# A change to a kernel

A Trainium2 kernel in Tile for eight cores. Each change is traced through the code before it is run; then its result is given, and at the end why.

## The inputs

From the reference program:

~~~python
D_MODEL = 1024
BATCH = 1
SEQ = 2048
DEPTH = 1
GRID_W = 64
CTX_LEN = 256
FOURIER_WIDTH = D_MODEL // 4
FOURIER_GROUPS = 4
FOURIER_GROUP_DIM = FOURIER_WIDTH // FOURIER_GROUPS
RET_WIDTH = D_MODEL - FOURIER_WIDTH
RET_HEADS = 6
RET_V_DIM = RET_WIDTH // RET_HEADS
RET_QK_DIM = RET_V_DIM // 2
RET_QK_WIDTH = RET_HEADS * RET_QK_DIM
RET_CHUNK = 128
ROPE_BASE = 10000.0
D_FF = -(-8 * D_MODEL // (3 * 256)) * 256
PROJ_WIDTH = FOURIER_WIDTH + 2 * RET_QK_WIDTH + 2 * RET_WIDTH
LN_EPS = 1e-6
DEEPNORM_ALPHA = (2.0 * DEPTH) ** 0.25
DEEPNORM_BETA = (8.0 * DEPTH) ** -0.25
kernel_name = "hymba_fnet_retnet_deepnorm_dit"
F32 = jnp.float32
_first_inputs = setup_float32
_narrow_inputs = setup_float32
~~~

The reference program's inputs, by name, type and shape, before any split over the cores:

~~~text
x: bfloat16 [1, 2048, 1024]
c: bfloat16 [1, 1024]
ctx: bfloat16 [1, 256, 1024]
c_ctx: bfloat16 [1024]
w_mod: bfloat16 [1, 1024, 6144]
b_mod: bfloat16 [1, 6144]
w_in: bfloat16 [1, 1024, 2560]
w_out: bfloat16 [1, 1024, 1024]
decay_fwd: bfloat16 [1, 6]
decay_bwd: bfloat16 [1, 6]
ln1_g: bfloat16 [1, 1024]
ln1_b: bfloat16 [1, 1024]
w_ffn_gate: bfloat16 [1, 1024, 2816]
w_ffn_up: bfloat16 [1, 1024, 2816]
w_ffn_down: bfloat16 [1, 2816, 1024]
ln2_g: bfloat16 [1, 1024]
ln2_b: bfloat16 [1, 1024]
~~~

## The kernel

This version passes the check below. Parts that the changes do not touch are left out, as marked.

~~~python
import numpy as np
import ml_dtypes
from contextlib import ExitStack
import concourse.bass as bass
import concourse.tile as tile
from concourse import mybir
from concourse.libnrt import PhysicalAddress, get_dma_mask_from_physical, logical_to_physical_core_id
BF = mybir.dt.bfloat16
F32 = mybir.dt.float32
ACTF = mybir.ActivationFunctionType
ALU = mybir.AluOpType
ALPHA = 2.0 ** 0.25
EPS = 1e-6
GROUPS = [list(range(8))]
NB = ml_dtypes.bfloat16
def input_shard_spec():
    return {"x": (None, ("core_a", "core_b", "hbm"), None)}
def _tables():
    N = 2048
    n = np.arange(1024)
    dft = np.zeros((8, 8, 128, 512), np.float64)
    for i in range(8):
# ... lines 23 to 65 left out
    ident = np.eye(128)
    return (dft.astype(NB), cb.astype(NB), rope.astype(NB).reshape(8, 128, 512), small.astype(NB), ident.astype(NB))
def kernel(tc, ins, outs):
# ... lines 69 to 71 left out
    dft_d = nc.inline_tensor(dft_np, name="dft_tab")
# ... lines 73 to 79 left out
    V, A, G, T, S = nc.vector, nc.scalar, nc.gpsimd, nc.tensor, nc.sync
    E = mybir.EngineType
    IO = dict(allow_small_or_imprecise_dtypes=True)
    with ExitStack() as es:
        P = es.enter_context(tc.sbuf_pool(name="persist", bufs=1))
        PS = es.enter_context(tc.psum_pool(name="ps", bufs=1))
        W2 = es.enter_context(tc.sbuf_pool(name="ffnw", bufs=1))
        es.enter_context(tc.manual_schedule(engines={E.PE, E.DVE, E.Activation, E.Pool, E.SP}))
        def ps(tag, shape=(128, 512), dt=F32):
            return PS.tile(list(shape), dt, name=tag, tag=tag, bufs=4 if tag == "y" else 2)
        ident = P.tile([128, 128], BF, name="ident")
        ident32 = P.tile([16, 16], F32, name="ident32")
        x_sb = [P.tile([128, 1024], BF, name=f"x{t}") for t in range(2)]
        mixT = P.tile([128, 8, 256], BF, name="mixT")
        modT = P.tile([128, 16, 2], F32, name="modT")
        mod2T = P.tile([128, 16], F32, name="mod2T")
        gt2b = P.tile([128, 1024], BF, name="gt2b")
        x1 = [P.tile([128, 1024], BF, name=f"x1_{t}") for t in range(2)]
        u2T = P.tile([128, 8, 256], BF, name="u2T")
        eps_t = P.tile([128, 1], F32, name="eps")
        eps_a = P.tile([128, 1], F32, name="epsa")
        mhalf = P.tile([128, 6], F32, name="mhalf")
        sel = P.tile([8, 4, 128], BF, name="sel")
        gtb = P.tile([8, 512], BF, name="gtb")
        mall2 = P.tile([8, 512], F32, name="mall2")
        ph1 = ExitStack()
        Bp = ph1.enter_context(tc.sbuf_pool(name="phB", bufs=1))
        phA = ExitStack()
        Q = phA.enter_context(tc.sbuf_pool(name="phA", bufs=1))
        ctx_sb = [Q.tile([128, 1024], BF, name=f"ctx{t}") for t in range(2)]
        hat_ = Q.tile([128, 2, 1024], BF, name="hatx", tag="hat", bufs=1)
        hat = [hat_[:, t, :] for t in range(2)]
        wctx = Q.tile([128, 8, 288], BF, name="wctx")
        c_sb = Q.tile([16, 128], BF, name="c_sb")
        zeros = mixT[:, 0:2, :].rearrange("p a b -> p (a b)")
        ones = P.tile([1, 32], BF, name="ones")
        wm1 = Q.tile([128, 8, 256], BF, name="wm1", tag="w256", bufs=3)
        bm1 = Q.tile([1, 256], BF, name="bm1")
        rope = Q.tile([128, 2, 2, 2, 64], BF, name="rope")
        small = Bp.tile([128, 126], BF, name="small")
        lgin = Bp.tile([128, 12], BF, name="lgin")
        bm2 = Q.tile([1, 512], BF, name="bm2")
        cbt = Bp.tile([128, 2, 128], BF, name="cbt")
        msg = Bp.tile([128, 1376], BF, name="msg")
        recv = Bp.tile([128, 8, 1376], BF, name="recv")
# ... lines 125 to 129 left out
        A.dma_start(out=c_sb[0:8, :], in_=ins["c"][0].rearrange("(k p) -> k p", p=128))
        A.dma_start(out=c_sb[8:16, :], in_=ins["c_ctx"][:].rearrange("(k p) -> k p", p=128))
        A.dma_start(out=ident[:], in_=ident_d[:, :])
        S.dma_start(out=x_sb[0][:], in_=x_d[0:128, :])
        S.dma_start(out=x_sb[1][:], in_=x_d[128:256, :])
        A.preload_act_table_set("natural_log_exp_and_others")
        pid = nc.sync.partition_id()
        pidg = nc.gpsimd.partition_id()
        S.dma_start(out=wm1[:], in_=wm_v[:, :, bass.ds(pid * 256, 256)])
        S.dma_start(out=bm1[:], in_=ins["b_mod"][:, bass.ds(pid * 256, 256)])
        S.dma_start(out=ident32[:], in_=ident32_d[:, :])
        sc_sb = Bp.tile([128, 8, 32], BF, name="sc_sb")
        mrow = Q.tile([128, 64], F32, name="mrow")
# ... lines 143 to 149 left out
        def warm(tag, n, cols=512):
            p_ = ps(tag)
            for _ in range(n):
                T.matmul(p_[:, 0:cols], lhsT=zeros[:, 0:128], rhs=zeros[:, 0:cols], start=True, stop=True)
        def load_w(name, c0, n):
            t_ = Q.tile([128, 8, n], BF, name=name, tag="w256" if n == 256 else "wp", bufs=3 if n == 256 else 2)
            S.dma_start(out=t_[:], in_=w_in_v[:, :, c0:c0 + n])
            return t_
        def load_w768(t_, c0, i):
            S.dma_start(out=t_[:, :, i * 384:(i + 1) * 384], in_=w_in_v[:, :, c0 + i * 384:c0 + (i + 1) * 384])
            return t_[:, :, i * 384:(i + 1) * 384]
        wk = load_w("wk", 640, 384)
        S.dma_start(out=lgin[:, 0:6], in_=ins["decay_fwd"][:, :].to_broadcast([128, 6]))
        S.dma_start(out=lgin[:, 6:12], in_=ins["decay_bwd"][:, :].to_broadcast([128, 6]))
        S.dma_start(out=small[:], in_=small_d[bass.ds(pid, 1)].rearrange("o p c -> (o p) c"))
        S.dma_start(out=rope[:].rearrange("p a b c d -> p (a b c d)"),
                    in_=rope_d[bass.ds(pid, 1)].rearrange("o p c -> (o p) c"))
        zpos = Bp.tile([128, 2, 2], F32, name="zpos")
        G.iota(zpos[:, 0, :], [[-128, 2]], base=255, channel_multiplier=-1, **IO)
        G.iota(zpos[:, 1, :], [[128, 2]], base=0, channel_multiplier=1, **IO)
        ex = Q.tile([128, 256], F32, name="ex")
        G.iota(ex[0:64, :], [[1, 256]], base=1, channel_multiplier=0, **IO)
        G.iota(ex[64:128, :], [[-1, 256]], base=256, channel_multiplier=0, **IO)
        rel = Q.tile([128, 3, 128], F32, name="rel")
        G.iota(rel[:, 0:2, :], [[128, 2], [1, 128]], base=0, channel_multiplier=-1, **IO)
        G.iota(rel[:, 2, :], [[-1, 128]], base=128, channel_multiplier=1, **IO)
        relA = Q.tile([128, 128], F32, name="relA")
        relB = Q.tile([128, 128], F32, name="relB")
        G.tensor_scalar(out=relA[:], in0=rel[:, 0, :], scalar1=0.0, scalar2=None, op0=ALU.max)
        G.tensor_scalar(out=relB[:], in0=rel[:, 0, :], scalar1=-1.0, scalar2=0.0, op0=ALU.mult, op1=ALU.max)
        def stats(st, hh, src):
            V.bn_stats(out=st[:, hh, :], in_=src)
        def new_st(tag, n=2):
            st = P.tile([128, n, 6], F32, name="st" + tag, tag=f"st{n}", bufs=4)
            mv = P.tile([128, 2], F32, name="mv" + tag, tag="mv", bufs=4)
            rs = P.tile([128, 1], F32, name="rs" + tag, tag="rs", bufs=4)
            return st, mv, rs
        def aggr_ln(st, mv, rs, eps=None):
            V.bn_aggr(out=mv[:], in_=st[:].rearrange("p a b -> p (a b)"))
            A.activation(out=rs[:], in_=mv[:, 1:2], func=ACTF.Ln, bias=(eps_t if eps is None else eps)[:])
            A.activation(out=rs[:], in_=rs[:], func=ACTF.Exp, scale=-0.5)
        def aggr_pow(st, mv, rs, eps):
            V.bn_aggr(out=mv[:], in_=st[:].rearrange("p a b -> p (a b)"))
            V.tensor_scalar_add(rs[:], mv[:, 1:2], eps)
            G.tensor_tensor(out=rs[:], in0=rs[:], in1=mhalf[:, 0:1], op=ALU.pow)
        def normalize(dst, src, mv, rs):
            V.tensor_scalar(out=dst, in0=src, scalar1=mv[:, 0:1], scalar2=rs[:], op0=ALU.subtract, op1=ALU.mult)
        def halves(tl):
            return tl[:, 0:512], tl[:, 512:1024]
        e_sb = Q.tile([128, 2, 8], F32, name="e_sb")
        mall = Q.tile([16, 256], F32, name="mall")
        trp = {}
        def transposes(nm, src, t):
            for half in range(2):
                if t == 0:
                    trp[nm, half] = ps("y", (128, 4, 256), BF)
                for k in range(4):
                    T.transpose(trp[nm, half][:, k, t * 128:(t + 1) * 128],
                                src[:, (half * 4 + k) * 128:(half * 4 + k + 1) * 128], ident[:])
        def modulate(nm, dst, ci):
            for kk in range(8):
                src = trp[nm, kk // 4][:, kk % 4, :]
                if kk >= 4:
                    A.activation(out=dst[:, kk, :], in_=src, func=ACTF.Identity,
                                 bias=modT[:, kk, ci:ci + 1], scale=modT[:, 8 + kk, ci:ci + 1])
                else:
                    V.tensor_scalar(out=dst[:, kk, :], in0=src, scalar1=modT[:, 8 + kk, ci:ci + 1],
                                    scalar2=modT[:, kk, ci:ci + 1], op0=ALU.mult, op1=ALU.add)
        lg = Bp.tile([128, 12], F32, name="lg")
        lt1 = Bp.tile([128, 12], F32, name="lt1")
        lgp = Bp.tile([128, 6], F32, name="lgp")
        lgs = Bp.tile([128, 6], F32, name="lgs")
        zt = Bp.tile([128, 2, 2, 6], F32, name="zt")
        wcmb = Bp.tile([128, 9, 6], F32, name="wcmb")
        xiT = Bp.tile([128, 6, 256], BF, name="xiT")
        D = Bp.tile([128, 6, 2, 256], BF, name="Dmask")
        diag = Bp.tile([128, 54, 64], BF, name="diag")
        dup = Bp.tile([128, 2, 64], BF, name="dup")
        def mask_off(h):
            A.activation(out=D[:, h, 0, 128:256], in_=rel[:, 1, :], func=ACTF.Exp, scale=lg[:, h:h + 1])
            A.activation(out=D[:, h, 1, 0:128], in_=rel[:, 2, :], func=ACTF.Exp, scale=lg[:, 6 + h:7 + h])
        def mask_diag(h, n):
            A.activation(out=D[:, h:h + n, 0, 0:128], in_=tm[:, h:h + n, :], func=ACTF.Exp)
        def xi_head(h):
            A.activation(out=xiT[:, h, :], in_=ex[:], func=ACTF.Exp, scale=lgp[:, h:h + 1])
        diag_todo = [(s_, h) for h in range(6) for s_ in range(9)]
        def diags(n, eng=G):
            for _ in range(min(n, len(diag_todo))):
                s_, h = diag_todo.pop(0)
                eng.tensor_scalar(out=diag[:, s_ * 6 + h, :], in0=dup[:, 0, :], scalar1=wcmb[:, s_, h:h + 1], scalar2=None, op0=ALU.mult)
        with tc.collective(replica_groups=GROUPS, shared_outs=[mall[:]], sems=1) as cc:
            warm("y", 7)
            pc = ps("b", (128, 2, 8), BF)
            T.transpose(pc[:].rearrange("p a b -> p (a b)"), c_sb[:], ident[0:16, 0:16])
            A.activation(out=e_sb[:], in_=pc[:], func=ACTF.Exp, scale=-1.0)
            A.activation(out=e_sb[:], in_=e_sb[:], func=ACTF.Ln, bias=1.0)
            A.activation(out=e_sb[:], in_=e_sb[:], func=ACTF.Exp, scale=-1.0)
            warm("y", 6)
            st0, st1 = new_st("x0"), new_st("x1")
            stats(st0[0], 0, x_sb[0][:, 0:512])
            stats(st0[0], 1, x_sb[0][:, 512:1024])
            aggr_ln(*st0)
            V.tensor_tensor(out=sc_sb[:, :, 0:2].rearrange("p k c -> p c k"), in0=pc[:], in1=e_sb[:], op=ALU.mult)
            stats(st1[0], 0, x_sb[1][:, 0:512])
            normalize(hat[0], x_sb[0][:], st0[1], st0[2])
            stats(st1[0], 1, x_sb[1][:, 512:1024])
            def gemv(p_, n, w, bias):
                for k in range(8):
                    for j in range(4):
                        T.matmul(p_[32 * j:32 * j + 32, 0:n], lhsT=sc_sb[:, k, :], rhs=w(k, j), start=k == 0, stop=False)
                for j in range(4):
                    T.matmul(p_[32 * j:32 * j + 32, 0:n], lhsT=ones[:], rhs=bias[:, j * n:(j + 1) * n], start=False, stop=True)
            def bcast(dst, src, rows, n, sem):
                inc = 0
                for j in range(4):
                    inc += cc.remote_dma_broadcast_einops(dst[:, j * n:(j + 1) * n], src[32 * j:32 * j + rows, :],
                                                          remote_sem=sem, repeat="R p f -> S (R p) f")
                cc.wait_inc(sem, inc, acquire=[dst[:]])
            pm = ps("a")
            gemv(pm, 64, lambda k, j: wm1[:, k, 64 * j:64 * j + 64], bm1)
# ... lines 270 to 276 left out
            wvt = Q.tile([128, 8, 768], BF, name="wvt", tag="wv", bufs=1)
# ... lines 278 to 282 left out
        wf = load_w("wf", 0, 256)
        wq = load_w("wq", 256, 384)
        wm2 = []
        for i in range(2):
            t_ = Q.tile([128, 8, 256], BF, name=f"wm2_{i}", tag="w256", bufs=3)
            S.dma_start(out=t_[:], in_=wm_v[:, :, bass.ds(pid * 512 + 2048 + 256 * i, 256)])
            wm2.append(t_)
        S.dma_start(out=bm2[:], in_=ins["b_mod"][:, bass.ds(pid * 512 + 2048, 512)])
        wgt_ = Q.tile([128, 8, 768], BF, name="wgt", tag="wv", bufs=1)
        wgt = []
        def big(name, shape):
            return W2.tile(shape, BF, name=name, tag="fw", bufs=4)
        tm = W2.tile([128, 16, 128], F32, name="dtmp", tag="fw", bufs=4)
        dft = big("dft", [128, 8, 512])
# ... lines 297 to 302 left out
        V.tensor_copy(out=modT[:, 0:8, :].rearrange("p (r j) c -> p j r c", j=2), in_=pmt[:, :, 0:4, :])
        V.tensor_scalar_add(modT[:, 8:16, :].rearrange("p (r j) c -> p j r c", j=2), pmt[:, :, 4:8, :], 1.0)
        uT = Q.tile([128, 8, 256], BF, name="uT")
# ... lines 306 to 308 left out
        V.tensor_scalar(out=lt1[:], in0=lgin[:], scalar1=-1.0, scalar2=None, op0=ALU.mult)
        V.tensor_tensor(out=lt1[:], in0=lgin[:], in1=lt1[:], op=ALU.min)
        A.activation(out=lt1[:], in_=lt1[:], func=ACTF.Exp)
        A.activation(out=lt1[:], in_=lt1[:], func=ACTF.Ln, bias=1.0)
        V.tensor_scalar(out=lg[:], in0=lgin[:], scalar1=0.0, scalar2=None, op0=ALU.min)
        V.tensor_tensor(out=lg[:], in0=lg[:], in1=lt1[:], op=ALU.subtract)
        V.tensor_copy(out=lgp[0:64, :], in_=lg[0:64, 0:6])
        V.tensor_copy(out=lgp[64:128, :], in_=lg[64:128, 6:12])
# ... lines 317 to 320 left out
        V.tensor_tensor(out=wcmb[:], in0=lgs[:].unsqueeze(1).to_broadcast([128, 9, 6]),
                        in1=small[:, 0:54].rearrange("p (s h) -> p s h", s=9), op=ALU.mult)
        A.activation(out=wcmb[:], in_=wcmb[:], func=ACTF.Exp)
        V.tensor_tensor(out=wcmb[:], in0=wcmb[:], in1=small[:, 54:108].rearrange("p (s h) -> p s h", s=9), op=ALU.mult)
# ... lines 325 to 328 left out
        A.activation(out=zt[:], in_=zt[:], func=ACTF.Exp)
        def proj_mm(wt, ts, n, tag="a"):
            p_ = [ps(tag) for _ in ts]
            for k in range(8):
                for i, t in enumerate(ts):
                    T.matmul(p_[i][:, 0:n], lhsT=uT[:, k, t * 128:(t + 1) * 128], rhs=wt[:, k, :], start=k == 0, stop=k == 7)
            return p_
        def rope_raw(psrc, nm):
            raw = Q.tile([128, 384], BF, name="raw" + nm, tag="raw", bufs=2)
            A.copy(out=raw[:], in_=psrc[:, 0:384])
            return raw
        def do_rope(raw, t, qk, nm):
            t1 = Q.tile([128, 6, 64], BF, name="rt1" + nm, tag="rt1", bufs=2)
            t2 = Q.tile([128, 6, 2, 2, 16], BF, name="rt2" + nm, tag="rt2", bufs=2)
            r = Bp.tile([128, 6, 64], BF, name="r" + nm)
            raw3 = raw[:].rearrange("p (h e) -> p h e", h=6)
            V.tensor_tensor(out=t1[:], in0=raw3, in1=rope[:, t, qk, 0, :].unsqueeze(1).to_broadcast([128, 6, 64]), op=ALU.mult)
            raw5 = raw[:].rearrange("p (h a b e) -> p h a b e", h=6, a=2, b=2)
            sn = rope[:, t, qk, 1, :].rearrange("p (a b e) -> p a b e", a=2, b=2)
            for b in range(2):
                V.tensor_tensor(out=t2[:, :, :, b, :], in0=raw5[:, :, :, 1 - b, :],
                                in1=sn[:, :, b, :].unsqueeze(1).to_broadcast([128, 6, 2, 16]), op=ALU.mult)
            V.tensor_tensor(out=r[:].rearrange("p h e -> p (h e)"), in0=t1[:].rearrange("p h e -> p (h e)"),
                            in1=t2[:].rearrange("p h a b e -> p (h a b e)"), op=ALU.add)
            return r
        k_r, kz = [], []
        def k_side(raw, t):
            k_r.append(do_rope(raw, t, 1, f"k{t}"))
            z_ = Bp.tile([128, 6, 2, 64], BF, name=f"kz{t}")
            for d in range(2):
                V.tensor_tensor(out=z_[:, :, d, :], in0=k_r[t][:],
                                in1=zt[:, d, t, :].unsqueeze(2).to_broadcast([128, 6, 64]), op=ALU.mult)
            kz.append(z_)
        with tc.collective(replica_groups=GROUPS, shared_outs=[recv[:], mall2[:]], sems=2) as cc:
            pk = proj_mm(wk, (0, 1), 384)
            raws = [rope_raw(pk[t], f"k{t}") for t in range(2)]
            for j in range(3):
                G.tensor_copy(out=wctx[:, :, 64 * j:64 * j + 64], in_=wk[:, :, bass.ds(((pidg * 3 + j) // 4) * 64, 64)])
            k_side(raws[0], 0)
            diags(6)
            G.tensor_copy(out=wctx[:, :, 192:288], in_=wvt[:, :, bass.ds(pidg * 96, 96)])
            for i in range(2):
                wgt.append(load_w768(wgt_, 1792, i))
            S.dma_start(out=cbt[:], in_=cb_d[:, :, :])
            diags(34)
            v_sb = [Bp.tile([128, 768], BF, name=f"v{t}") for t in range(2)]
            cst_ = [new_st("c0"), new_st("c1")]
            for i in range(2):
                for t in range(2):
                    p_, = proj_mm(wv[i], (t,), 384, "b")
                    A.copy(out=v_sb[t][:, i * 384:(i + 1) * 384], in_=p_[:, 0:384])
                    mask_off(2 * i + t)
                    if i == 0 and t == 0:
                        stats(cst_[0][0], 0, ctx_sb[0][:, 0:512])
                        stats(cst_[0][0], 1, ctx_sb[0][:, 512:1024])
                        V.bn_aggr(out=cst_[0][1][:], in_=cst_[0][0][:].rearrange("p a b -> p (a b)"))
                        k_side(raws[1], 1)
                        stats(cst_[1][0], 0, ctx_sb[1][:, 0:512])
                        stats(cst_[1][0], 1, ctx_sb[1][:, 512:1024])
                        V.bn_aggr(out=cst_[1][1][:], in_=cst_[1][0][:].rearrange("p a b -> p (a b)"))
                    if i == 1:
                        A.activation(out=cst_[t][2][:], in_=cst_[t][1][:, 1:2], func=ACTF.Ln, bias=eps_t[:])
                        A.activation(out=cst_[t][2][:], in_=cst_[t][2][:], func=ACTF.Exp, scale=-0.5)
                        normalize(ctx_sb[t][:], ctx_sb[t][:], cst_[t][1], cst_[t][2])
            for h in range(4):
                xi_head(h)
            for t in range(2):
                transposes("c", ctx_sb[t], t)
            zu = Bp.tile([128, 4, 3], F32, name="zu")
            zum = Bp.tile([128, 4, 6], F32, name="zum")
            ztf = zt[:].rearrange("p d t h -> p (d t) h")
            ucT = Q.tile([128, 8, 256], BF, name="ucT", tag="hat", bufs=1)
            modulate("c", ucT, 1)
            for j in range(3):
                V.tensor_tensor(out=zum[:], in0=ztf,
                                in1=small[:, 108 + 6 * j:114 + 6 * j].unsqueeze(1).to_broadcast([128, 4, 6]), op=ALU.mult)
                V.tensor_reduce(out=zu[:, :, j:j + 1], in_=zum[:], op=ALU.add, axis=mybir.AxisListType.X)
            p_, = proj_mm(wf, (0,), 256, "b")
            A.copy(out=msg[:, 864:1120], in_=p_[:, 0:256])
            for h in range(6):
                A.activation(out=tm[:, h, :], in_=relB[:], func=ACTF.Identity, scale=lg[:, 6 + h:7 + h])
            for i, r in enumerate((0, 1, 6, 7)):
                V.tensor_copy(out=sel[:, i, :], in_=ident[0:8, r:r + 1].to_broadcast([8, 128]))
            pcs = [ps("y"), ps("y")]
            for k in range(8):
                for t in range(2):
                    T.matmul(pcs[t][:, 0:288], lhsT=ucT[:, k, t * 128:(t + 1) * 128], rhs=wctx[:, k, :], start=k == 0, stop=k == 7)
            kcz, vc = [], []
            for t in range(2):
                kcz.append(Bp.tile([128, 3, 2, 64], BF, name=f"kcz{t}"))
            for t in range(2):
                z_ = kcz[t]
                for d in range(2):
                    V.tensor_tensor(out=z_[:, :, d, :], in0=pcs[t][:, 0:192].rearrange("p (j e) -> p j e", j=3),
                                    in1=zu[:, 2 * d + t, :].unsqueeze(2).to_broadcast([128, 3, 64]), op=ALU.mult)
                v_ = Bp.tile([128, 96], BF, name=f"vc{t}")
                A.copy(out=v_[:], in_=pcs[t][:, 192:288])
                vc.append(v_)
            p_, = proj_mm(wf, (1,), 256, "b")
            A.copy(out=msg[:, 1120:1376], in_=p_[:, 0:256])
            for h in range(6):
                V.scalar_tensor_tensor(out=tm[:, h, :], in0=relA[:], scalar=lg[:, h:h + 1], in1=tm[:, h, :], op0=ALU.mult, op1=ALU.add)
            for h in (4, 5):
                xi_head(h)
                mask_off(h)
            mask_diag(0, 6)
            pkv = [ps("a"), ps("a")]
            for h in range(6):
                dst = pkv[h // 4][:, (h % 4) * 128:(h % 4 + 1) * 128]
                for t in range(2):
                    T.matmul(dst, lhsT=kz[t][:, h].rearrange("p a b -> p (a b)"), rhs=v_sb[t][:, h * 128:(h + 1) * 128],
                             start=t == 0, stop=t == 1)
            for j in range(3):
                for t in range(2):
                    T.matmul(pkv[1][:, 256 + 32 * j:288 + 32 * j], lhsT=kcz[t][:, j].rearrange("p a b -> p (a b)"),
                             rhs=vc[t][:, 32 * j:32 * j + 32], start=t == 0, stop=t == 1)
            V.tensor_copy(out=msg[:, 0:512], in_=pkv[0][:])
            A.copy(out=msg[:, 512:864], in_=pkv[1][:, 0:352])
            inc = cc.remote_dma_broadcast_einops(recv[:], msg[:], remote_sem=cc.sems[0], repeat="R p f -> S p R f")
            cc.wait_inc(cc.sems[0], inc, acquire=[recv[:]])
            q_r = []
            qkT = Bp.tile([128, 2, 3, 256], BF, name="qkT")
            def qk_transpose(i, src, tag="b"):
                pt = ps(tag, (128, 4, 256), BF)
                for pr in range(3):
                    for t in range(2):
                        T.transpose(pt[:, pr, t * 128:(t + 1) * 128],
                                    src[t][:, 2 * pr:2 * pr + 2, :].rearrange("p h e -> p (h e)"), ident[:])
                A.copy(out=qkT[:, i], in_=pt[:, 0:3, :])
            qk_transpose(1, k_r, "y")
            for t in range(2):
                p_, = proj_mm(wq, (t,), 384, "b")
                raw = rope_raw(p_, f"q{t}")
                q_r.append(do_rope(raw, t, 0, f"q{t}"))
            pm2 = ps("a")
            gemv(pm2, 128, lambda k, j: wm2[j // 2][:, k, 128 * (j % 2):128 * (j % 2) + 128], bm2)
            mrow2 = Q.tile([128, 128], F32, name="mrow2")
            A.copy(out=mrow2[:], in_=pm2[:, 0:128])
            bcast(mall2, mrow2, 1, 128, cc.sems[1])
        G.tensor_copy(out=dft[0:1, 0, 0:1], in_=ident[0:1, 0:1])
        S.dma_start(out=dft[:], in_=dft_d[bass.ds(pid, 1)].rearrange("o a p c -> p (o a) c"))
        for i in range(2):
            G.tensor_copy(out=wo[i][0:1, 0, 0:1], in_=ident[0:1, 0:1])
            S.dma_start(out=wo[i][:], in_=wo_v[:, 4 * i:4 * i + 4, :])
        V.tensor_copy(out=D[:, :, 1, 128:256], in_=D[:, :, 0, 0:128])
        sg = [Bp.tile([128, 768], BF, name=f"sg{t}") for t in range(2)]
        def gate_proj(i, t):
            p_, = proj_mm(wgt[i], (t,), 384, "a")
            A.activation(out=sg[t][:, i * 384:(i + 1) * 384], in_=p_[:, 0:384], func=ACTF.Silu)
        A.preload_act_table_set("silu_and_others")
        diags(14)
        V.tensor_scalar(out=gtb[:], in0=mall2[:], scalar1=1.0 / ALPHA, scalar2=None, op0=ALU.mult)
        diags(54, V)
        gt1b = Bp.tile([128, 1024], BF, name="gt1b")
        def gt_mm(i, tag):
            pp = [ps(tag) for hh in range(2)]
            for hh in range(2):
                T.matmul(pp[hh][:], lhsT=sel[:, 2 * i + hh, :], rhs=gtb[:], start=True, stop=True)
            return pp
        def gt_copy(pp, dst):
            for hh in range(2):
                A.copy(out=dst[:, hh * 512:(hh + 1) * 512], in_=pp[hh][:])
        gate_proj(0, 0)
        qk_transpose(0, q_r)
        gate_proj(0, 1)
        def scores(h2, tag):
            pp = [ps(tag, (128, 2, 256)) for b in range(2)]
            for l in range(2):
                for b in range(2):
                    T.matmul(pp[b][:, l, :], lhsT=qkT[64 * b:64 * b + 64, 1, h2, l * 128:(l + 1) * 128],
                             rhs=qkT[64 * b:64 * b + 64, 0, h2, :], start=True, stop=True)
            for b in range(2):
                V.tensor_tensor(out=D[:, 2 * h2 + b], in0=pp[b][:], in1=D[:, 2 * h2 + b], op=ALU.mult)
        q3T = Bp.tile([128, 6, 256], BF, name="q3T")
        q3v = q3T[:].rearrange("p (m b) r -> p b m r", b=2)
        xiv = xiT[:].rearrange("p (m b) r -> p b m r", b=2)
        def cross_q(m0, mn, tag):
            pp = [ps(tag, (128, 2, 256)) for b in range(2)]
            for m in range(mn):
                for b in range(2):
                    T.matmul(pp[b][:, m, :], lhsT=dup[64 * b:64 * b + 64].rearrange("p a b -> p (a b)"),
                             rhs=qkT[64 * b:64 * b + 64, 0, m0 + m, :], start=True, stop=True)
            for b in range(2):
                V.tensor_tensor(out=q3v[:, b, m0:m0 + mn], in0=pp[b][:, 0:mn, :], in1=xiv[:, b, m0:m0 + mn], op=ALU.mult)
        scores(0, "b")
        scores(1, "y")
        scores(2, "y")
        gate_proj(1, 0)
        gt_copy(gt_mm(0, "y"), gt1b)
        cross_q(0, 2, "b")
        gate_proj(1, 1)
        pmt2 = ps("a", (128, 4, 8))
        for j in range(4):
            T.transpose(pmt2[:, j, :], mall2[:, j * 128:(j + 1) * 128], ident32[0:8, 0:8])
        V.tensor_copy(out=mod2T[:, 0:8].rearrange("p (r j) -> p j r", j=4), in_=pmt2[:, :, 2:4])
        V.tensor_scalar_add(mod2T[:, 8:16].rearrange("p (r j) -> p j r", j=4), pmt2[:, :, 4:6], 1.0)
        cross_q(2, 1, "b")
        A.preload_act_table_set("natural_log_exp_and_others")
        y = [[ps("y"), ps("y")] for t in range(2)]
        for t in range(2):
            for h in range(6):
                for l in range(2):
                    T.matmul(y[t][h // 4][:, (h % 4) * 128:(h % 4 + 1) * 128], lhsT=D[:, h, l, t * 128:(t + 1) * 128],
                             rhs=v_sb[l][:, h * 128:(h + 1) * 128], start=l == 0 and h % 4 == 0, stop=False)
        def fold_wo(eng, ks):
            for k in ks:
                eng.tensor_tensor(out=wo[k // 4][:, k % 4, :], in0=wo[k // 4][:, k % 4, :], in1=gt1b[:], op=ALU.mult)
        phA.close()
        Q = ph1.enter_context(tc.sbuf_pool(name="phC", bufs=1, reuse_waits="tile"))
        fw = []
        def load_ffn(gi, a_):
            S.dma_start(out=a_[:, 0], in_=wg_v[:, :, gi * 256:(gi + 1) * 256])
            S.dma_start(out=a_[:, 1], in_=wu_v[:, :, gi * 256:(gi + 1) * 256])
            fw.append(a_)
        lnb1 = Q.tile([128, 2, 1024], BF, name="lnb1")
        for i, nme in enumerate(["ln1_g", "ln1_b"]):
            S.dma_start(out=lnb1[:, i, :], in_=ins[nme][:, :].to_broadcast([128, 1024]))
        for gi in range(4):
            load_ffn(gi, big("g0", [128, 2, 8, 256]) if gi == 0 else Q.tile([128, 2, 8, 256], BF, name=f"g{gi}"))
        fold_wo(G, (2, 3, 7))
        cst = Q.tile([128, 8, 96], BF, name="cst")
        V.tensor_copy(out=cst[:], in_=recv[:, :, 768:864])
        cst_f = cst[:].rearrange("p a b -> p (a b)")
        fp = Q.tile([128, 2, 4, 512], BF, name="fpm")
        S_sb = Q.tile([128, 768], BF, name="S_sb")
        for h in range(6):
            if h % 2:
                continue
            pS = [ps("a"), ps("b")]
            for s in range(9):
                for hh in (h, h + 1):
                    rhs = recv[:, s, hh * 128:(hh + 1) * 128] if s < 8 else cst_f[:, hh * 128:(hh + 1) * 128]
                    for d in range(2):
                        src = slice(64 * (d ^ (hh % 2)), 64 * (d ^ (hh % 2)) + 64)
                        T.matmul(pS[hh % 2][64 * d:64 * d + 64, 0:128], lhsT=diag[src, s * 6 + hh, :],
                                 rhs=rhs[src, :], start=s == 0, stop=s == 8)
            for hh in (h, h + 1):
                A.copy(out=S_sb[:, hh * 128:(hh + 1) * 128], in_=pS[hh % 2][:, 0:128])
        V.tensor_tensor(out=fp[:, 0], in0=recv[:, 0:4, 864:1376], in1=recv[:, 4:8, 864:1376], op=ALU.add)
        V.tensor_tensor(out=fp[:, 1], in0=recv[:, 0:4, 864:1376], in1=recv[:, 4:8, 864:1376], op=ALU.subtract)
        fold_wo(V, (0, 1, 4, 5, 6))
        yg = [Q.tile([128, 768], BF, name=f"yg{t}") for t in range(2)]
        ss = [Q.tile([128, 6], F32, name=f"ss{t}") for t in range(2)]
        def ysl(t, h):
            return y[t][h // 4][:, (h % 4) * 128:(h % 4 + 1) * 128]
# ... lines 574 to 577 left out
        for t in range(2):
            for h in range(6):
                junk = Q.tile([128, 128], F32, name="junk", tag="junk", bufs=2)
                A.activation(out=junk[:], in_=ysl(t, h), func=ACTF.Square, scale=128.0 ** -0.5, accum_out=ss[t][:, h:h + 1])
            A.activation(out=ss[t][:], in_=ss[t][:], func=ACTF.Ln, bias=eps_t[:])
            A.activation(out=ss[t][:], in_=ss[t][:], func=ACTF.Exp, scale=-0.5)
        pf = []
        for ct in range(2):
# ... lines 586 to 591 left out
            a_sb = Q.tile([128, 2, 2, 128], BF, name=f"a_sb{ct}")
            A.copy(out=a_sb[:].rearrange("p a b c -> p (a b c)"), in_=p_[:])
            pf.append(a_sb)
        def gate_y(t):
            for h in range(6):
                V.scalar_tensor_tensor(out=yg[t][:, h * 128:(h + 1) * 128], in0=ysl(t, h),
                                       scalar=ss[t][:, h:h + 1], in1=sg[t][:, h * 128:(h + 1) * 128], op0=ALU.mult, op1=ALU.mult)
        def mix_y(t):
            pt = [ps(tag, (128, 8, 128), BF) for tag in "ab"]
            for h in range(6):
                T.transpose(pt[h // 3][:, h % 3, :], yg[t][:, h * 128:(h + 1) * 128], ident[:])
            A.copy(out=mixT[:, 2:5, t * 128:(t + 1) * 128], in_=pt[0][:, 0:3, :])
            V.tensor_copy(out=mixT[:, 5:8, t * 128:(t + 1) * 128], in_=pt[1][:, 0:3, :])
        gate_y(0)
        mix_y(0)
        for ct in range(2):
            p2 = ps("b", (128, 2, 128))
            for cs in range(2):
                T.matmul(p2[:], lhsT=cbt[:, cs, :], rhs=pf[ct][:, :, cs, :], start=cs == 0, stop=cs == 1)
            V.tensor_copy(out=mixT[:, ct, :].rearrange("p (m q) -> p q m", q=2), in_=p2[:])
        gate_y(1)
        def affine(pz, st, tag, pool, lnb, dst, n=1, done=None, act=True):
            if act:
                aggr_ln(*st, eps_a)
            else:
                aggr_pow(*st, EPS / (ALPHA * ALPHA))
            nm = P.tile([128, 1], F32, name="nm" + tag, tag="nm", bufs=4)
            w = 512 // n
            sl = [slice(i * w, (i + 1) * w) for i in range(n)]
            z = [pool.tile([128, 512], BF, name="zn", tag="zn", bufs=4) for hh in range(2)]
# ... lines 622 to 630 left out
            for i in range(n):
# ... lines 632 to 635 left out
                V.tensor_tensor(out=dst(1, i), in0=z[1][:, sl[i]], in1=lnb[:, 1, hs], op=ALU.add)
        def out_mm(pz, res, terms, n, after=None):
            for c0, cw in [(0, 512), (512, 512)] if n == 1 else [(512, 256), (0, 512), (768, 256)]:
                p_ = pz[c0 // 512][:, c0 % 512:c0 % 512 + cw]
                T.matmul(p_, lhsT=ident[:], rhs=res[:, c0:c0 + cw], start=True, stop=False)
                for j, (l_, r_) in enumerate(terms):
                    T.matmul(p_, lhsT=l_, rhs=r_[:, c0:c0 + cw], start=False, stop=j == len(terms) - 1)
                if after:
                    after(c0, p_)
# ... lines 645 to 650 left out
        def ln1_a(t, st):
            su = new_st(f"u{t}")
            affine(pzs[t], st, f"a{t}", Q, lnb1, lambda hh, i: x1[t][:, hh * 512:(hh + 1) * 512],
                   done=lambda: stats(su[0], 0, x1[t][:, 0:512]), act=t == 0)
            stats(su[0], 1, x1[t][:, 512:1024])
            if t == 0:
                aggr_ln(*su)
            else:
                aggr_pow(*su, EPS)
            return su
        def ln1_b(t, su):
            h_ = Q.tile([128, 1024], BF, name=f"xh2_{t}")
            pt = [ps("y", (128, 4, 128), BF) for hh in range(2)]
            for hh in range(2):
                normalize(h_[:, hh * 512:(hh + 1) * 512], x1[t][:, hh * 512:(hh + 1) * 512], su[1], su[2])
                for k in range(4 * hh, 4 * hh + 4):
                    T.transpose(pt[hh][:, k % 4, :], h_[:, k * 128:(k + 1) * 128], ident[:])
            return pt
        def ln1_c(t, pt):
            for k in range(8):
                if k >= 4:
                    A.activation(out=u2T[:, k, t * 128:(t + 1) * 128], in_=pt[1][:, k % 4, :], func=ACTF.Identity,
                                 bias=mod2T[:, k:k + 1], scale=mod2T[:, 8 + k:9 + k])
                else:
                    V.tensor_scalar(out=u2T[:, k, t * 128:(t + 1) * 128], in0=pt[0][:, k, :], scalar1=mod2T[:, 8 + k:9 + k],
                                    scalar2=mod2T[:, k:k + 1], op0=ALU.mult, op1=ALU.add)
        def ffn_mm(gi, c0, n):
            pg, pu = ps("a", (128, 2, 256)), ps("b", (128, 2, 256))
            for p_, w_ in ((pg, fw[gi][:, 0]), (pu, fw[gi][:, 1])):
                for sub in range(2):
                    for k in range(8):
                        T.matmul(p_[:, sub, 0:n], lhsT=w_[:, k, sub * 128:(sub + 1) * 128], rhs=u2T[:, k, c0:c0 + n],
                                 start=k == 0, stop=k == 7)
            return pg, pu
        def ffn_act(gi, c0, n, pp):
            s_ = W2.tile([128, 2, 256], BF, name="fs", tag="fs", bufs=2)
            A.activation(out=s_[:, :, 0:n], in_=pp[0][:, :, 0:n], func=ACTF.Silu)
            V.tensor_tensor(out=hT[:, 2 * gi:2 * gi + 2, c0:c0 + n], in0=pp[1][:, :, 0:n], in1=s_[:, :, 0:n], op=ALU.mult)
        hT = W2.tile([128, 22, 256], BF, name="hT")
        s0, s1 = new_st("p0", 3), new_st("p1")
# ... lines 691 to 712 left out
        R = es.enter_context(tc.sbuf_pool(name="phase2", bufs=1, reuse_waits="tile"))
        wd = [R.tile([128, 2, 1024], BF, name=f"wd{i}") for i in range(11)]
        lnb2 = R.tile([128, 2, 1024], BF, name="lnb2")
        def load_wd(i):
            S.dma_start(out=wd[i][:], in_=wd_v[:, 2 * i:2 * i + 2, :])
        def fold_wd(i):
            for j in range(2):
                V.tensor_tensor(out=wd[i][:, j, :], in0=wd[i][:, j, :], in1=gt2b[:], op=ALU.mult)
# ... lines 721 to 738 left out
        oall = [[R.tile([128, 8, 512 // npcs[t]], BF, name=f"oall{t}{pc}") for pc in range(2 * npcs[t])] for t in range(2)]
        o_ = [[R.tile([128, 512 // npcs[t]], BF, name=f"o{t}{pc}") for pc in range(2 * npcs[t])] for t in range(2)]
        with tc.collective(replica_groups=GROUPS, shared_outs=[oall[t][hh][:] for t in range(2) for hh in range(2 * npcs[t])], sems=6) as cc:
            for t in range(2):
                pz = [ps("y"), ps("y")]
                st = new_st(f"o{t}", 2 + t)
                blk = []
                def block_stats(c0, p_):
                    stats(st[0], len(blk), p_)
                    blk.append(c0)
# ... lines 749 to 752 left out
                for arm in tc.SwitchCoreId([E.Pool, E.SP], n=256):
                    r = arm.logical % 8
                    if r == 0 and t == 0:
                        cc.wait_entry_barrier(synchronizes=[oall[0][0][:]])
                    for pc in range(2 * npc):
                        w = 512 // npc
                        sl = slice(pc * w, (pc + 1) * w)
                        sem = cc.sems[2 * t + pc]
                        if r == 0:
                            S.dma_start(out=out_v[t][:, 0, sl], in_=o_[t][pc][:])
                            cc.wait_inc(sem, 80, acquire=[oall[t][pc][:]])
                            S.dma_start(out=out_v[t][:, 1:8, sl], in_=oall[t][pc][:, 1:8, :])
                        else:
# ... lines 766 to 770 left out
~~~

## The check

Each version is built for the chip and then run in the instruction-level simulator with its race detector on. The run must end, and the outputs must be finite and agree with the reference within bounds. A version can fail by a data race, a semaphore race, a deadlock, NaN or inf, wrong values, a read of memory that it has not written, or a refusal by the build. The simulator fills memory that was never written with NaN and refuses most reads of bytes that still belong to an earlier tile. Tile gives a tile its slot at its first write; tiles of one tag take their slots in the order in which the code first writes them, while other ready work may be reordered; a deadlock over slots is found when the kernel is built. The race detector takes semaphore waits and drains, with what follows from them, as order. Queue order serves between TensorE's matmuls and transposes, except in the row-tile case below; on another engine it does not order a compute instruction's write after an earlier compute instruction's read, whatever the distance. It also counts as data races, when nothing orders them, two engines on one PSUM bank and 32-partition quadrant, reads included; two matmuls from different row tiles of one tiling mode into one bank and quadrant; and two Pool instructions in which different Q7 cores both read or both write the same 16 partitions, the cores being counted from each operand's start partition. A wait on an engine's compute instruction covers its earlier compute instructions. Most reads of SBUF or PSUM bytes last written under another tensor's name are refused, padding included.

## Change 1, to the kernel above

~~~diff
--- before.py
+++ after.py
@@ -232,11 +232,10 @@
             A.activation(out=D[:, h:h + n, 0, 0:128], in_=tm[:, h:h + n, :], func=ACTF.Exp)
         def xi_head(h):
             A.activation(out=xiT[:, h, :], in_=ex[:], func=ACTF.Exp, scale=lgp[:, h:h + 1])
-        diag_todo = [(s_, h) for h in range(6) for s_ in range(9)]
-        def diags(n, eng=G):
-            for _ in range(min(n, len(diag_todo))):
-                s_, h = diag_todo.pop(0)
-                eng.tensor_scalar(out=diag[:, s_ * 6 + h, :], in0=dup[:, 0, :], scalar1=wcmb[:, s_, h:h + 1], scalar2=None, op0=ALU.mult)
+        def diags(s0, s1):
+            n = (s1 - s0) * 6
+            G.tensor_tensor(out=diag[:, s0 * 6:s1 * 6, :], in0=dup[:, 0, :].unsqueeze(1).to_broadcast([128, n, 64]),
+                            in1=wcmb[:, s0:s1, :].rearrange("p s h -> p (s h)").unsqueeze(2).to_broadcast([128, n, 64]), op=ALU.mult)
         with tc.collective(replica_groups=GROUPS, shared_outs=[mall[:]], sems=1) as cc:
             warm("y", 7)
             pc = ps("b", (128, 2, 8), BF)
@@ -352,61 +351,79 @@
                             in1=t2[:].rearrange("p h a b e -> p (h a b e)"), op=ALU.add)
             return r
         k_r, kz = [], []
-        def k_side(raw, t):
-            k_r.append(do_rope(raw, t, 1, f"k{t}"))
+        def k_scaled(t):
             z_ = Bp.tile([128, 6, 2, 64], BF, name=f"kz{t}")
             for d in range(2):
-                V.tensor_tensor(out=z_[:, :, d, :], in0=k_r[t][:],
+                G.tensor_tensor(out=z_[:, :, d, :], in0=k_r[t][:],
                                 in1=zt[:, d, t, :].unsqueeze(2).to_broadcast([128, 6, 64]), op=ALU.mult)
             kz.append(z_)
+        qkT = Bp.tile([128, 2, 3, 256], BF, name="qkT")
+        def qk_transpose(i, src, tag="b"):
+            pt = ps(tag, (128, 4, 256), BF)
+            for pr in range(3):
+                for t in range(2):
+                    T.transpose(pt[:, pr, t * 128:(t + 1) * 128],
+                                src[t][:, 2 * pr:2 * pr + 2, :].rearrange("p h e -> p (h e)"), ident[:])
+            A.copy(out=qkT[:, i], in_=pt[:, 0:3, :])
+        sg = [Bp.tile([128, 768], BF, name=f"sg{t}") for t in range(2)]
+        def gate_proj(i, t):
+            p_, = proj_mm(wgt[i], (t,), 384, "a")
+            A.copy(out=sg[t][:, i * 384:(i + 1) * 384], in_=p_[:, 0:384])
+        v_sb = [Bp.tile([128, 768], BF, name=f"v{t}") for t in range(2)]
+        cst_ = [new_st("c0"), new_st("c1")]
+        def ctx_stats(t):
+            stats(cst_[t][0], 0, ctx_sb[t][:, 0:512])
+            stats(cst_[t][0], 1, ctx_sb[t][:, 512:1024])
+            aggr_ln(*cst_[t])
+        def v_proj(i, t):
+            p_, = proj_mm(wv[i], (t,), 384, "b")
+            A.copy(out=v_sb[t][:, i * 384:(i + 1) * 384], in_=p_[:, 0:384])
+        def f_proj(t):
+            p_, = proj_mm(wf, (t,), 256, "b")
+            A.copy(out=msg[:, 864 + 256 * t:1120 + 256 * t], in_=p_[:, 0:256])
+        zu = Bp.tile([128, 4, 3], F32, name="zu")
+        zum = Bp.tile([128, 4, 6], F32, name="zum")
+        ztf = zt[:].rearrange("p d t h -> p (d t) h")
+        mrow2 = Q.tile([1, 512], F32, name="mrow2")
         with tc.collective(replica_groups=GROUPS, shared_outs=[recv[:], mall2[:]], sems=2) as cc:
             pk = proj_mm(wk, (0, 1), 384)
             raws = [rope_raw(pk[t], f"k{t}") for t in range(2)]
             for j in range(3):
                 G.tensor_copy(out=wctx[:, :, 64 * j:64 * j + 64], in_=wk[:, :, bass.ds(((pidg * 3 + j) // 4) * 64, 64)])
-            k_side(raws[0], 0)
-            diags(6)
+            diags(0, 3)
+            diags(3, 6)
             G.tensor_copy(out=wctx[:, :, 192:288], in_=wvt[:, :, bass.ds(pidg * 96, 96)])
             for i in range(2):
                 wgt.append(load_w768(wgt_, 1792, i))
             S.dma_start(out=cbt[:], in_=cb_d[:, :, :])
-            diags(34)
-            v_sb = [Bp.tile([128, 768], BF, name=f"v{t}") for t in range(2)]
-            cst_ = [new_st("c0"), new_st("c1")]
-            for i in range(2):
-                for t in range(2):
-                    p_, = proj_mm(wv[i], (t,), 384, "b")
-                    A.copy(out=v_sb[t][:, i * 384:(i + 1) * 384], in_=p_[:, 0:384])
-                    mask_off(2 * i + t)
-                    if i == 0 and t == 0:
-                        stats(cst_[0][0], 0, ctx_sb[0][:, 0:512])
-                        stats(cst_[0][0], 1, ctx_sb[0][:, 512:1024])
-                        V.bn_aggr(out=cst_[0][1][:], in_=cst_[0][0][:].rearrange("p a b -> p (a b)"))
-                        k_side(raws[1], 1)
-                        stats(cst_[1][0], 0, ctx_sb[1][:, 0:512])
-                        stats(cst_[1][0], 1, ctx_sb[1][:, 512:1024])
-                        V.bn_aggr(out=cst_[1][1][:], in_=cst_[1][0][:].rearrange("p a b -> p (a b)"))
-                    if i == 1:
-                        A.activation(out=cst_[t][2][:], in_=cst_[t][1][:, 1:2], func=ACTF.Ln, bias=eps_t[:])
-                        A.activation(out=cst_[t][2][:], in_=cst_[t][2][:], func=ACTF.Exp, scale=-0.5)
-                        normalize(ctx_sb[t][:], ctx_sb[t][:], cst_[t][1], cst_[t][2])
-            for h in range(4):
-                xi_head(h)
+            v_proj(0, 0)
+            ctx_stats(0)
+            mask_off(0)
+            k_r.append(do_rope(raws[0], 0, 1, "k0"))
+            k_scaled(0)
+            v_proj(0, 1)
+            ctx_stats(1)
+            mask_off(1)
+            normalize(ctx_sb[0][:], ctx_sb[0][:], cst_[0][1], cst_[0][2])
+            normalize(ctx_sb[1][:], ctx_sb[1][:], cst_[1][1], cst_[1][2])
+            k_r.append(do_rope(raws[1], 1, 1, "k1"))
+            k_scaled(1)
+            v_proj(1, 0)
+            mask_off(2)
             for t in range(2):
                 transposes("c", ctx_sb[t], t)
-            zu = Bp.tile([128, 4, 3], F32, name="zu")
-            zum = Bp.tile([128, 4, 6], F32, name="zum")
-            ztf = zt[:].rearrange("p d t h -> p (d t) h")
             ucT = Q.tile([128, 8, 256], BF, name="ucT", tag="hat", bufs=1)
             modulate("c", ucT, 1)
+            diags(6, 9)
             for j in range(3):
                 V.tensor_tensor(out=zum[:], in0=ztf,
                                 in1=small[:, 108 + 6 * j:114 + 6 * j].unsqueeze(1).to_broadcast([128, 4, 6]), op=ALU.mult)
                 V.tensor_reduce(out=zu[:, :, j:j + 1], in_=zum[:], op=ALU.add, axis=mybir.AxisListType.X)
-            p_, = proj_mm(wf, (0,), 256, "b")
-            A.copy(out=msg[:, 864:1120], in_=p_[:, 0:256])
+            v_proj(1, 1)
+            f_proj(0)
             for h in range(6):
                 A.activation(out=tm[:, h, :], in_=relB[:], func=ACTF.Identity, scale=lg[:, 6 + h:7 + h])
+            mask_off(3)
             for i, r in enumerate((0, 1, 6, 7)):
                 V.tensor_copy(out=sel[:, i, :], in_=ident[0:8, r:r + 1].to_broadcast([8, 128]))
             pcs = [ps("y"), ps("y")]
@@ -415,23 +432,16 @@
                     T.matmul(pcs[t][:, 0:288], lhsT=ucT[:, k, t * 128:(t + 1) * 128], rhs=wctx[:, k, :], start=k == 0, stop=k == 7)
             kcz, vc = [], []
             for t in range(2):
-                kcz.append(Bp.tile([128, 3, 2, 64], BF, name=f"kcz{t}"))
-            for t in range(2):
-                z_ = kcz[t]
+                z_ = Bp.tile([128, 3, 2, 64], BF, name=f"kcz{t}")
                 for d in range(2):
                     V.tensor_tensor(out=z_[:, :, d, :], in0=pcs[t][:, 0:192].rearrange("p (j e) -> p j e", j=3),
                                     in1=zu[:, 2 * d + t, :].unsqueeze(2).to_broadcast([128, 3, 64]), op=ALU.mult)
+                kcz.append(z_)
                 v_ = Bp.tile([128, 96], BF, name=f"vc{t}")
                 A.copy(out=v_[:], in_=pcs[t][:, 192:288])
                 vc.append(v_)
-            p_, = proj_mm(wf, (1,), 256, "b")
-            A.copy(out=msg[:, 1120:1376], in_=p_[:, 0:256])
-            for h in range(6):
-                V.scalar_tensor_tensor(out=tm[:, h, :], in0=relA[:], scalar=lg[:, h:h + 1], in1=tm[:, h, :], op0=ALU.mult, op1=ALU.add)
-            for h in (4, 5):
-                xi_head(h)
-                mask_off(h)
-            mask_diag(0, 6)
+            f_proj(1)
+            xi_head(0)
             pkv = [ps("a"), ps("a")]
             for h in range(6):
                 dst = pkv[h // 4][:, (h % 4) * 128:(h % 4 + 1) * 128]
@@ -446,39 +456,30 @@
             A.copy(out=msg[:, 512:864], in_=pkv[1][:, 0:352])
             inc = cc.remote_dma_broadcast_einops(recv[:], msg[:], remote_sem=cc.sems[0], repeat="R p f -> S p R f")
             cc.wait_inc(cc.sems[0], inc, acquire=[recv[:]])
+            G.tensor_copy(out=dft[0:1, 0, 0:1], in_=ident[0:1, 0:1])
+            S.dma_start(out=dft[:], in_=dft_d[bass.ds(pid, 1)].rearrange("o a p c -> p (o a) c"))
+            qk_transpose(1, k_r, "y")
             q_r = []
-            qkT = Bp.tile([128, 2, 3, 256], BF, name="qkT")
-            def qk_transpose(i, src, tag="b"):
-                pt = ps(tag, (128, 4, 256), BF)
-                for pr in range(3):
-                    for t in range(2):
-                        T.transpose(pt[:, pr, t * 128:(t + 1) * 128],
-                                    src[t][:, 2 * pr:2 * pr + 2, :].rearrange("p h e -> p (h e)"), ident[:])
-                A.copy(out=qkT[:, i], in_=pt[:, 0:3, :])
-            qk_transpose(1, k_r, "y")
+            for h in range(6):
+                V.scalar_tensor_tensor(out=tm[:, h, :], in0=relA[:], scalar=lg[:, h:h + 1], in1=tm[:, h, :], op0=ALU.mult, op1=ALU.add)
             for t in range(2):
                 p_, = proj_mm(wq, (t,), 384, "b")
                 raw = rope_raw(p_, f"q{t}")
+                if t == 0:
+                    mask_diag(0, 6)
                 q_r.append(do_rope(raw, t, 0, f"q{t}"))
+            mask_off(4)
+            mask_off(5)
+            V.tensor_copy(out=D[:, :, 1, 128:256], in_=D[:, :, 0, 0:128])
             pm2 = ps("a")
             gemv(pm2, 128, lambda k, j: wm2[j // 2][:, k, 128 * (j % 2):128 * (j % 2) + 128], bm2)
-            mrow2 = Q.tile([128, 128], F32, name="mrow2")
-            A.copy(out=mrow2[:], in_=pm2[:, 0:128])
-            bcast(mall2, mrow2, 1, 128, cc.sems[1])
-        G.tensor_copy(out=dft[0:1, 0, 0:1], in_=ident[0:1, 0:1])
-        S.dma_start(out=dft[:], in_=dft_d[bass.ds(pid, 1)].rearrange("o a p c -> p (o a) c"))
+            for j in range(4):
+                V.tensor_copy(out=mrow2[:, 128 * j:128 * j + 128], in_=pm2[32 * j:32 * j + 1, 0:128])
+            inc = cc.remote_dma_broadcast_einops(mall2[:], mrow2[:], remote_sem=cc.sems[1], repeat="R p f -> S (R p) f")
+            cc.wait_inc(cc.sems[1], inc, acquire=[mall2[:]])
         for i in range(2):
             G.tensor_copy(out=wo[i][0:1, 0, 0:1], in_=ident[0:1, 0:1])
             S.dma_start(out=wo[i][:], in_=wo_v[:, 4 * i:4 * i + 4, :])
-        V.tensor_copy(out=D[:, :, 1, 128:256], in_=D[:, :, 0, 0:128])
-        sg = [Bp.tile([128, 768], BF, name=f"sg{t}") for t in range(2)]
-        def gate_proj(i, t):
-            p_, = proj_mm(wgt[i], (t,), 384, "a")
-            A.activation(out=sg[t][:, i * 384:(i + 1) * 384], in_=p_[:, 0:384], func=ACTF.Silu)
-        A.preload_act_table_set("silu_and_others")
-        diags(14)
-        V.tensor_scalar(out=gtb[:], in0=mall2[:], scalar1=1.0 / ALPHA, scalar2=None, op0=ALU.mult)
-        diags(54, V)
         gt1b = Bp.tile([128, 1024], BF, name="gt1b")
         def gt_mm(i, tag):
             pp = [ps(tag) for hh in range(2)]
@@ -489,6 +490,8 @@
             for hh in range(2):
                 A.copy(out=dst[:, hh * 512:(hh + 1) * 512], in_=pp[hh][:])
         gate_proj(0, 0)
+        for h in (1, 2):
+            xi_head(h)
         qk_transpose(0, q_r)
         gate_proj(0, 1)
         def scores(h2, tag):
@@ -514,16 +517,15 @@
         scores(1, "y")
         scores(2, "y")
         gate_proj(1, 0)
-        gt_copy(gt_mm(0, "y"), gt1b)
+        for h in (3, 4, 5):
+            xi_head(h)
         cross_q(0, 2, "b")
         gate_proj(1, 1)
-        pmt2 = ps("a", (128, 4, 8))
-        for j in range(4):
-            T.transpose(pmt2[:, j, :], mall2[:, j * 128:(j + 1) * 128], ident32[0:8, 0:8])
-        V.tensor_copy(out=mod2T[:, 0:8].rearrange("p (r j) -> p j r", j=4), in_=pmt2[:, :, 2:4])
-        V.tensor_scalar_add(mod2T[:, 8:16].rearrange("p (r j) -> p j r", j=4), pmt2[:, :, 4:6], 1.0)
+        A.preload_act_table_set("silu_and_others")
+        for t in range(2):
+            A.activation(out=sg[t][:], in_=sg[t][:], func=ACTF.Silu)
+        A.preload_act_table_set("natural_log_exp_and_others")
         cross_q(2, 1, "b")
-        A.preload_act_table_set("natural_log_exp_and_others")
         y = [[ps("y"), ps("y")] for t in range(2)]
         for t in range(2):
             for h in range(6):
@@ -545,7 +547,7 @@
             S.dma_start(out=lnb1[:, i, :], in_=ins[nme][:, :].to_broadcast([128, 1024]))
         for gi in range(4):
             load_ffn(gi, big("g0", [128, 2, 8, 256]) if gi == 0 else Q.tile([128, 2, 8, 256], BF, name=f"g{gi}"))
-        fold_wo(G, (2, 3, 7))
+        V.tensor_scalar(out=gtb[:], in0=mall2[:], scalar1=1.0 / ALPHA, scalar2=None, op0=ALU.mult)
         cst = Q.tile([128, 8, 96], BF, name="cst")
         V.tensor_copy(out=cst[:], in_=recv[:, :, 768:864])
         cst_f = cst[:].rearrange("p a b -> p (a b)")
@@ -566,6 +568,8 @@
                 A.copy(out=S_sb[:, hh * 128:(hh + 1) * 128], in_=pS[hh % 2][:, 0:128])
         V.tensor_tensor(out=fp[:, 0], in0=recv[:, 0:4, 864:1376], in1=recv[:, 4:8, 864:1376], op=ALU.add)
         V.tensor_tensor(out=fp[:, 1], in0=recv[:, 0:4, 864:1376], in1=recv[:, 4:8, 864:1376], op=ALU.subtract)
+        gt_copy(gt_mm(0, "a"), gt1b)
+        fold_wo(G, (2, 3, 7))
         fold_wo(V, (0, 1, 4, 5, 6))
         yg = [Q.tile([128, 768], BF, name=f"yg{t}") for t in range(2)]
         ss = [Q.tile([128, 6], F32, name=f"ss{t}") for t in range(2)]
@@ -602,7 +606,12 @@
                 T.transpose(pt[h // 3][:, h % 3, :], yg[t][:, h * 128:(h + 1) * 128], ident[:])
             A.copy(out=mixT[:, 2:5, t * 128:(t + 1) * 128], in_=pt[0][:, 0:3, :])
             V.tensor_copy(out=mixT[:, 5:8, t * 128:(t + 1) * 128], in_=pt[1][:, 0:3, :])
+        pmt2 = ps("b", (128, 4, 8))
+        for j in range(4):
+            T.transpose(pmt2[:, j, :], mall2[:, j * 128:(j + 1) * 128], ident32[0:8, 0:8])
         gate_y(0)
+        V.tensor_copy(out=mod2T[:, 0:8].rearrange("p (r j) -> p j r", j=4), in_=pmt2[:, :, 2:4])
+        V.tensor_scalar_add(mod2T[:, 8:16].rearrange("p (r j) -> p j r", j=4), pmt2[:, :, 4:6], 1.0)
         mix_y(0)
         for ct in range(2):
             p2 = ps("b", (128, 2, 128))
~~~

### Trace

1. The hunks in order.
   - (a) `diags` becomes one broadcast `G.tensor_tensor` per range of s, writing `diag`, reading `dup` and `wcmb`.
   - (b) `k_side` splits into `do_rope` on V and `k_scaled` on G; `qkT`, `sg`, `v_sb`, `zu`, `zum` and the helpers move up; `gate_proj` now copies instead of applying Silu; `mrow2` becomes [1, 512].
   - (c) The first collective part is reordered: v, ctx, mask and f work, tags "b" and "y".
   - (d) `kcz` is created inside its loop; five `xi_head` calls, the `tm` update and `mask_diag` move later.
   - (e) The `dft` load moves before the second broadcast, which becomes one call on `cc.sems[1]`.
   - (f) Silu runs in place on `sg` between two table preloads.
   - (g) `gtb`, `gt_mm(0)` (tag "a"), `fold_wo(G, ...)` and `pmt2` (tag "b") move later.

2. `diags`. For (0, 3), n = 18; the output is `diag[:, 0:18, :]`, 18 x 64. `wcmb[:, 0:3, :]` flattens to index s*6+h, so row 7 takes s=1, h=1, as the reader `diag[src, s * 6 + hh, :]` expects. The calls (0,3), (3,6), (6,9) give rows 0-17, 18-35, 36-53: all 54. Operands are SBUF, which GpSimd may use; the step-0 dimensions are inputs only. All operands start at partition 0, so each Q7 core stays in its own 16 partitions. The last call precedes the `pS` loop in program order, and Tile tracks that dependency.

3. `k_scaled`. Does G read `k_r[t]` before V writes it? `k_r.append(do_rope(raws[0], 0, 1, "k0"))` stands before `k_scaled(0)`, and likewise for t=1. `z_[:, :, d, :]` for d=0,1 fills all 128 columns per head. The `pkv` matmuls come after both. In the Trainium skill on GPSIMD, consecutive Pool instructions are no barrier between cores; here each core reads partitions that other engines wrote, and writes its own, so that hazard has no site.

4. Slot order of "wv" (bufs=1). `wgt_` is first written by the SP load while `v_proj(0,0)` to `v_proj(1,1)` still have to read `wvt`. Can SP's wait block those readers? The readers need `uT`, `wv` and "b" slots. Before `v_proj(1,1)` the PE now performs the context transposes, whose inputs are `ctx_sb` normalized on V, with statistics on V and A. None of these needs anything SP issues after the `wgt_` load. G's copy from `wvt` precedes the load. The wait ends.

5. PSUM tag walk. "y" (4 slots): context transposes 2, `pcs` 2, `qk_transpose(1)` 1, `scores(1)` 2, `scores(2)` 2, then `y` 4. Each earlier tile has its last reader before its slot's next claimant in program order: `modulate`, the kcz/vc reads, `A.copy` into `qkT`, the score multiplies. Removing `gt_mm(0, "y")` removes two claims only. "b": the four v tiles and two f tiles are each followed by an `A.copy`. "a": `pk` is read by `rope_raw`, `pkv` by V and A before `pm2`, then the gates.

6. Mask coverage. `mask_off` runs for 0, 1, 2, 3, then 4, 5. `tm` gets Identity for six heads on A, then the V update before `mask_diag(0, 6)`, which is issued at t == 0 of the q loop. After it, `D[:, :, 1, 128:256]` is copied, so every part of D is written before `scores`. `xi_head` runs 0, then 1-2, then 3-5. `cross_q(0, 2, "b")` reads heads 0-3 and `cross_q(2, 1, "b")` heads 4-5, both after head 5. `ex` still lives, because `phA.close()` is later.

7. Activation tables. The Exp calls of `xi_head` and the plain copies run with the exp/ln set. `silu_and_others` is loaded after the last `gate_proj`; two Silu calls cover all 768 columns; the exp/ln set returns before the Ln/Exp on `ss`. The in-place Silu follows its own `A.copy` writes; Tile emits the wait for that read-after-write.

8. Second broadcast. `gemv` with n=128 leaves column block j at partitions 32j to 32j+31. V copies `pm2[32 * j:32 * j + 1, 0:128]` to `mrow2[:, 128 * j:128 * j + 128]`: j=0 gives 0-127, j=3 gives 384-511, so all 512 are written. Input and output start in different quadrants, but each copy has a single input, and the Trainium skill on VectorE limits only pairs of SBUF inputs. The read is fp32 from PSUM and the write goes to SBUF. Each sender fills one row of `mall2` [8, 512], and `cc.wait_inc(cc.sems[1], inc, acquire=[mall2[:]])` waits for the increment the call returned. Semaphore 0 serves only `recv`, so the counts do not mix.

9. `dft` early load. Tag "fw" has 4 slots. `tm` is written first, by Identity on A, then `dft`, then `wo[0]` and `wo[1]`, and `g0` is fifth. The first-write order is kept, since the Identity calls precede G's touch of `dft`. `g0` needs `tm` released; its last reader is `mask_diag`, earlier in program order. The DMA after the one-element G copy overlaps it and is ordered by dependency.

10. Late gate chain. `gtb` is written on V from `mall2` after the acquire. `gt_mm(0, "a")` takes two "a" slots after three `pS` tiles of that tag, each drained by `A.copy`. Do open `y` sums suffer from its `start=True`? The sums occupy "y" banks, and a start flag clears bits in its own bank only, so no. `gt_copy` writes all of `gt1b` before both folds. G folds k = 2, 3, 7 and V folds 0, 1, 4, 5, 6: eight disjoint slices. `out_mm` uses come later.

11. `pmt2` in "b". Its four transposes write 8 columns each in one bank. V reads them after `gate_y(0)`; `mix_y(0)` takes the next "b" slot, and `p2` the one after that, whose release by V stands earlier in program order. `gate_y(0)` depends on `y`, `ss` and `sg`, not on `mix_y`. No cycle. `mod2T` is read only in `ln1_c`. Lines 574-577 and 586-591 are left out.

12. Space. `mrow2` grows from 512 to 2048 bytes per partition. The printed tiles come to about 24.2 KB persistent, 46.1 KB in `ffnw`, 65.6 KB in `phB` and 68.2 KB in `phA`: about 204,000 of about 212,800 bytes. That leaves near 9 KB for unprinted tiles. The other moved tiles keep pools and sizes. No overflow is shown.

13. Weighing. No printed line yields a fault. The riskiest new access is the one-partition broadcast of `mrow2` with its cross-quadrant gather from `pm2`. It is closed by the four copies that fill columns 0-511 and by the `wait_inc` that acquires `mall2`. The next is the "wv" wait with the PE order changed, closed because nothing before `v_proj(1,1)` needs a later SP load. The forecast is a pass, with remaining doubt over the unprinted lines.

Verdict before the run: it passes the check (chance of passing: 80 in 100).

### Result

The version passed the check.

## Why change 1 passed

A near version read memory that it had not written, or went out of bounds:

~~~text
concourse.bass_interp.WorkerFailure: Worker process crashed during simulation: 6 (exit code 1), 7 (exit code 1), 8 (exit code 1)
Worker 6 raised RuntimeError: Attempt to read data for sbuf tensor gt1b_710 (id: 112) accessed memory that's uninitialized
(The other workers' errors are in this exception's `raised`, and on stderr.)
~~~

From that version to this one:

~~~diff
--- before.py
+++ after.py
@@ -569,7 +569,7 @@
         V.tensor_tensor(out=fp[:, 0], in0=recv[:, 0:4, 864:1376], in1=recv[:, 4:8, 864:1376], op=ALU.add)
         V.tensor_tensor(out=fp[:, 1], in0=recv[:, 0:4, 864:1376], in1=recv[:, 4:8, 864:1376], op=ALU.subtract)
+        gt_copy(gt_mm(0, "a"), gt1b)
         fold_wo(G, (2, 3, 7))
         fold_wo(V, (0, 1, 4, 5, 6))
-        gt_copy(gt_mm(0, "a"), gt1b)
         yg = [Q.tile([128, 768], BF, name=f"yg{t}") for t in range(2)]
         ss = [Q.tile([128, 6], F32, name=f"ss{t}") for t in range(2)]
~~~

The change moves `gt_copy` and `fold_wo(G, (2, 3, 7))` into new positions, and `gt1b` must still be written before either fold reads it. The change issues `gt_copy(gt_mm(0, "a"), gt1b)`, then `fold_wo(G, (2, 3, 7))`, then `fold_wo(V, (0, 1, 4, 5, 6))`. The two `A.copy` calls in `gt_copy` fill columns 0-511 and 512-1023, all 1024 that `in1=gt1b[:]` reads. Tile orders the folds on G and V behind those writes because the writes come earlier in the code.

The near version has the same calls with `gt_copy` after both folds. At the folds `gt1b` has no earlier writer, so no dependency on it can hold them. Its message says that `gt1b_710` "accessed memory that's uninitialized". It does not name the reading instruction, but the two versions differ only in whether `gt_copy` stands before or after the folds, so the read is one of the folds, the only printed reads of `gt1b`.

The rule comes from the message, the check and the way Tile tracks accesses: most reads of bytes that were never written are refused, reads like these folds' among them, and Tile's dependencies follow code order, so a write issued later cannot serve an earlier read. The original kernel was protected by its `gt_copy(gt_mm(0, "y"), gt1b)`, which stood well before its first fold.

On a chip. No chip run of this version is shown, and a pass in the simulator leaves that open.

The trace in hindsight. Step 10 decided it: "`gt_copy` writes all of `gt1b` before both folds", which is the order the near version breaks. Two steps hold false words.

Step 8: `cc.wait_inc` "waits for the increment the call returned". It executes nothing and holds no engine; this core's later accesses of `mall2` wait. Also in step 8, "start in different quadrants" fails for j=0, where both start at partition 0.

Step 1: "five `xi_head` calls" move later; all six do, head 0 now standing after `f_proj(1)`.

The space total recounts to 204,032 bytes, as stated. Step 9 rested on left-out lines for `wo` in tag "fw". The pass settles its slot doubt and the "wv" doubt for the build and the simulator.

To carry over. When a change moves the producer of a tile next to its consumers, check in code order that every byte is written before the first reader on each engine; Tile's dependencies cannot hold a read for a write that the code issues later.
